# A change to a kernel

A Trainium2 kernel in Tile. Each change is traced through the code before it is run; then its result is given, and at the end why.

## The inputs

From the reference program:

~~~python
D_MODEL = 1024
BATCH = 1
SEQ = 256
DEPTH = 2
N_BRANCHES = 4
BRANCH_WIDTH = D_MODEL // N_BRANCHES
MOBA_HEADS = 4
MOBA_HEAD_DIM = BRANCH_WIDTH // MOBA_HEADS
MOBA_BLOCK = 256
MOBA_TOPK = 3
Q_BLOCK = 128
CONV_WIDTH = 3
POOL_WINDOWS = (2, 4, 8, 16)
POOL_GROUP = BRANCH_WIDTH // len(POOL_WINDOWS)
DIFF_HEADS = 4
DIFF_V_DIM = BRANCH_WIDTH // DIFF_HEADS
DIFF_QK_DIM = DIFF_V_DIM // 2
REL_BUCKETS = 32
REL_MAX_DIST = 128
N_ATTN_HEADS = MOBA_HEADS + DIFF_HEADS
N_MIX_SLICES = 10
W_IN_WIDTH = N_MIX_SLICES * BRANCH_WIDTH + N_BRANCHES * D_MODEL
D_FF_DENSE = 2816
N_EXPERTS = 8
TOP_K_EXPERTS = 2
D_FF_EXPERT = 3584
N_DENSE = (DEPTH + 1) // 2
N_MOE = DEPTH // 2
RMS_EPS = 1e-6
SUBLN_EPS = 1e-5
NEG_INF = -1e30
kernel_name = "hybrid_moba_conv_pool_diffattn_moe"
_drawn_inputs = setup_inputs
def setup_inputs(seed: int = 0) -> dict:
    key = jax.random.key(seed)
    ks = jax.random.split(key, 20)
    def nrm(k, shape, scale):
        return jax.random.normal(k, shape, jnp.float32) * scale
    return {
        "x": nrm(ks[0], (BATCH, SEQ, D_MODEL), 1.0),
        "bias_table": nrm(ks[1], (REL_BUCKETS, N_ATTN_HEADS), 0.5),
        "mix_norm_g": 1.0 + nrm(ks[2], (DEPTH, D_MODEL), 0.05),
        "w_in": nrm(ks[3], (DEPTH, D_MODEL, W_IN_WIDTH), D_MODEL ** -0.5),
        "conv_w": nrm(ks[4], (DEPTH, CONV_WIDTH, BRANCH_WIDTH), CONV_WIDTH ** -0.5),
        "pool_w": nrm(ks[5], (DEPTH, len(POOL_WINDOWS), POOL_GROUP, POOL_GROUP), POOL_GROUP ** -0.5),
        "pool_scale": 1.0 + nrm(ks[6], (DEPTH, BRANCH_WIDTH), 0.1),
        "diff_lambda": nrm(ks[7], (DEPTH, 4, DIFF_QK_DIM), 0.1),
        "diff_subln_g": 1.0 + nrm(ks[8], (DEPTH, DIFF_V_DIM), 0.05),
        "branch_proj": nrm(ks[9], (DEPTH, N_BRANCHES, BRANCH_WIDTH, D_MODEL), BRANCH_WIDTH ** -0.5),
        "w_out": nrm(ks[10], (DEPTH, D_MODEL, D_MODEL), D_MODEL ** -0.5),
        "ffn_norm_g": 1.0 + nrm(ks[11], (DEPTH, D_MODEL), 0.05),
        "dense_w1": nrm(ks[12], (N_DENSE, D_MODEL, D_FF_DENSE), D_MODEL ** -0.5),
        "dense_w3": nrm(ks[13], (N_DENSE, D_MODEL, D_FF_DENSE), D_MODEL ** -0.5),
        "dense_w2": nrm(ks[14], (N_DENSE, D_FF_DENSE, D_MODEL), D_FF_DENSE ** -0.5),
        "moe_router": nrm(ks[15], (N_MOE, D_MODEL, N_EXPERTS), D_MODEL ** -0.5),
        "moe_w1": nrm(ks[16], (N_MOE, N_EXPERTS, D_MODEL, D_FF_EXPERT), D_MODEL ** -0.5),
        "moe_w3": nrm(ks[17], (N_MOE, N_EXPERTS, D_MODEL, D_FF_EXPERT), D_MODEL ** -0.5),
        "moe_w2": nrm(ks[18], (N_MOE, N_EXPERTS, D_FF_EXPERT, D_MODEL), D_FF_EXPERT ** -0.5),
        "final_norm_g": 1.0 + nrm(ks[19], (D_MODEL,), 0.05),
    }
def setup_inputs(seed=0):
    import zlib
    import numpy as np
    out = dict(_drawn_inputs(seed))
    spreads = {}
    factors = {}
    for name, (base, spread) in spreads.items():
        noise = np.random.default_rng([zlib.crc32(name.encode()), seed]).standard_normal(out[name].shape)
        drawn = base * np.exp(spread * noise) if base else spread * noise
        out[name] = __import__('jax').numpy.asarray(drawn.astype(out[name].dtype))
    for name, factor in factors.items():
        out[name] = (out[name] * factor).astype(out[name].dtype)
    return out
~~~

## The kernel

This version passes the check below. Parts that the changes do not touch are left out, as marked.

~~~python
import math
from contextlib import ExitStack
import numpy as np
import concourse.bass as bass
import concourse.tile as tile
from concourse import mybir
F32 = mybir.dt.float32
F32R = mybir.dt.float32r
BF16 = mybir.dt.bfloat16
I32 = mybir.dt.int32
U32 = mybir.dt.uint32
AF = mybir.ActivationFunctionType
ALU = mybir.AluOpType
AX = mybir.AxisListType
PSUM = bass.MemoryType.PSUM
DRAM = bass.MemoryType.DRAM
P = 128
D = 1024
S = 256
KC = D // P
NT = S // P
DEPTH = 2
BW = 256
FF = 2816
NE = 8
FE = 3584
CHUNKS = ((0, 1024), (1024, 1024), (2048, 1024), (3072, 512))
# ... lines 28 to 34 left out
RMS_EPS = 1e-6
ROOT_D = 32.0
SUBLN_EPS = 1e-5
LAM_INIT = [0.8 - 0.6 * math.exp(-0.3 * i) for i in range(DEPTH)]
EXT = 384
RAW_BUFS = 3
SPLIT_BUFS = 3
# ... lines 42 to 48 stand in the diff
NMIX = M_CNT + 2 * S
def cap(slot):
    return SLIM if slot >= NE - NSLIM else P
def _consts():
    c = np.zeros((P, NCONST), np.float32)
    c[:, C_U:C_U + P] = np.triu(np.ones((P, P)), 1)
    c[:, C_IOTA:C_IOTA + P] = np.arange(1, P + 1)
# ... lines 56 to 58 left out
    c[:, C_CAP:C_CAP + 8] = [cap(at + 1) for at in range(NE - 1)] + [cap(0)]
    return c
def _mixer_consts():
    c = np.zeros((P, NMIX), np.float32)
    c[:, M_J:M_J + P] = np.eye(P)[::-1]
    for g, w in enumerate(POOL_WINDOWS):
# ... lines 65 to 79 left out
class Stream:
    def __init__(self, nc, split_pool, specs, raws, fine=(), whole=()):
        self.nc, self.sp, self.specs, self.raws, self.fine, self.whole = nc, split_pool, specs, raws, fine, whole
        self.freed = set()
# ... lines 84 to 86 left out
        self.nraw = 0
        self.nsplit = 0
        self.ntake = 0
    def load(self, n=1):
        for _ in range(n):
            if self.nraw == len(self.specs):
                return
# ... lines 94 to 105 stand in the diff
        t, a = self.made[self.nsplit]
        hi = self.sp.tile([P, 2048], F32R, name="whi", tag="whi")
        lo = self.sp.tile([P, 2048], F32R, name="wlo", tag="wlo")
        n = 2048 // parts
        self.open = t, a, hi, lo, [slice(q * n, (q + 1) * n) for q in range(parts)]
    def high(self, q):
        t, a, hi, lo, cols = self.open
        self.nc.scalar.copy(out=hi[:, cols[q]], in_=t[:, cols[q]])
    def low(self, q, eng=None):
        t, a, hi, lo, cols = self.open
        (eng or self.nc.vector).tensor_sub(lo[:, cols[q]], t[:, cols[q]], hi[:, cols[q]])
    def done(self):
        t, a, hi, lo, cols = self.open
        self.open = None
        self.made[self.nsplit] = (hi.rearrange("p (a b) -> p a b", a=a), lo.rearrange("p (a b) -> p a b", a=a))
        self.free(self.nsplit)
        self.nsplit += 1
        while self.nsplit in self.whole:
            self.nsplit += 1
    def free(self, i=None):
        self.freed.add(self.ntake - 1 if i is None else i)
        while self.nfree in self.freed:
            self.nfree += 1
        self.load(self.nfree + len(self.raws) - self.nraw)
    def begin(self):
        if self.open is not None or self.nsplit == len(self.specs):
            return
        self.start(4 if self.nsplit in self.fine else 1)
        for q in range(len(self.open[4])):
            self.high(q)
    def finish(self, eng=None):
        if self.open is None:
            return
        for q in range(len(self.open[4])):
            self.low(q, eng)
        self.done()
    def split(self):
        self.begin()
        self.finish()
    def ahead(self, n):
        while self.nsplit < min(self.ntake + n, len(self.specs)):
            self.split()
    def take(self, look=2):
# ... lines 149 to 152 left out
        if self.ntake - 1 in self.whole:
# ... lines 154 to 156 left out
def trunk(tc, x, bias_table, mix_norm_g, w_in, conv_w, pool_w, pool_scale, diff_lambda, diff_subln_g,
          branch_proj, w_out, ffn_norm_g, dense_w1, dense_w3, dense_w2, moe_router, moe_w1, moe_w3,
          moe_w2, final_norm_g, identity, consts, mconsts, onehot, out):
    nc = tc.nc
    ctx = ExitStack()
    with ctx:
        ctx.enter_context(tc.manual_schedule())
        cp = ctx.enter_context(tc.tile_pool(name="cp", bufs=1))
# ... lines 165 to 171 left out
        spl = ctx.enter_context(tc.tile_pool(name="spl", bufs=SPLIT_BUFS))
        np_ = ctx.enter_context(tc.tile_pool(name="np", bufs=1))
        hp = ctx.enter_context(tc.tile_pool(name="hp", bufs=1))
        sm = ctx.enter_context(tc.tile_pool(name="sm", bufs=4))
# ... lines 176 to 179 left out
        mm = nc.tensor.matmul
        def mm3(o, lhs, rhs, first, last):
            mm(o, lhsT=lhs[0], rhs=rhs[0], start=first, stop=False)
            mm(o, lhsT=lhs[0], rhs=rhs[1], start=False, stop=False)
            mm(o, lhsT=lhs[1], rhs=rhs[0], start=False, stop=last)
        def copy_act(o, i):
            nc.scalar.copy(out=o, in_=i)
        xs = cp.tile([P, NT, D], F32, name="xs")
        ident = cp.tile([P, P], F32, name="ident")
        for t in range(NT):
            for n in range(2):
                f = slice(n * 512, (n + 1) * 512)
                nc.sync.dma_start(out=xs[:, t, f], in_=x[0, t * P:(t + 1) * P, f])
# ... lines 193 to 197 left out
        mix_cols = {n: i * BW for i, n in enumerate(["qa", "ka", "va", "xb", "bb", "cb", "pc", "qd", "kd", "vd"])}
        branch_order = (2, 1, 0, 3)
        specs = []
        for l in range(DEPTH):
            specs += [win_spec(l, mix_cols[n]) for n in mix_names]
            for b in branch_order:
                gates = [win_spec(l, 10 * BW + b * D + j * 256) for j in range(4)]
                proj = [branch_proj[l, b].rearrange("(k p) n -> p k n", p=P)]
                specs += proj + gates if b == branch_order[-1] else gates + proj
            wo = w_out[l].rearrange("(k p) n -> p k n", p=P)
            specs += [wo[:, 4 * k:4 * k + 4, n * 512:(n + 1) * 512] for n in range(2) for k in range(2)]
            if l % 2 == 0:
# ... lines 210 to 213 left out
                for u in range(FF // 256 + 1):
                    if u < FF // 256:
                        specs += [up[0][u], up[1][u]]
                    if u > 0:
                        specs.append(dn[u - 1])
        st = Stream(nc, spl, specs, [(rawp, "raw")] * RAW_BUFS, range(2))
        cst = cp.tile([P, NCONST], F32, name="cst")
# ... lines 221 to 236 left out
        def small_loads(oh):
# ... lines 238 to 245 left out
            nc.gpsimd.dma_start(out=dl.rearrange("p l m d -> p (l m d)"),
                                in_=diff_lambda.rearrange("l m d -> (l m d)").partition_broadcast(P))
# ... lines 248 to 262 left out
        def new_ss():
            return sm.tile([P, 2], F32, name="ss", tag="ss")
        def split_pair(pool, shape, tag, bufs=None):
# ... lines 266 to 298 left out
        class Norm:
# ... lines 300 to 322 left out
            def low(self, t, b):
                o = self.part_of(t, b)
                nc.vector.tensor_sub(self.hT[1][o], self.h.pop((t, b)), self.hT[0][o])
# ... lines 326 to 374 left out
        def setup_bias(mx, oh):
# ... lines 376 to 382 left out
            src = bass.AP(tensor=scr.tensor, offset=scr.offset, ap=[[1, P], [EXT, 8], [1, S]])
# ... lines 384 to 419 left out
        def mixer(l, mx, nxt, mtag, spare, idle):
# ... lines 421 to 522 left out
                    on = mx.tile([P, 512], F32, name="on", tag="s2")
# ... lines 524 to 540 left out
            def pool_sums():
# ... lines 542 to 547 left out
                cn = cmx[:, M_CNT:M_CNT + 2 * S].rearrange("p (c s) -> p c s", c=2)
# ... lines 549 to 558 left out
            def pool_mm():
# ... lines 560 to 567 left out
                for c in range(2):
                    sc = vecs[:, 44 + 2 * l + c:45 + 2 * l + c]
# ... lines 570 to 582 left out
            def step():
# ... lines 584 to 602 left out
            for i in range(6):
                s = []
                s.append((lambda h=i: d_S(h)) if i < 4 else None)
                if 0 <= i - 1 < 4:
                    s.append(lambda h=i - 1: d_T(h))
                if 0 <= i - 2 < 4:
                    s.append(lambda h=i - 2: d_V(h))
                d_steps.append(s)
            d_steps.append([d_N])
            d_steps.append([None, d_NT])
            begun = nxt.first(st)
            for name in mix_names:
                w = None if begun else st.take(0)
                after = []
                if name in ("va", "vd"):
                    pt = begun.pop(0)
                    u[name] = mx.tile([P, NT, BW], F32, name=name, tag=name)
                    copy_act(u[name].rearrange("p t c -> p (t c)"), pt)
                else:
                    pt = proj_T(w)
                    p3 = pt.rearrange("p (c s) -> p c s", c=2)
                    if name == "pc":
                        copy_act(ppad[:, :, 16:], p3)
                        after.append(pool_sums)
                    elif name == "cb":
                        nc.vector.tensor_mul(upad[:, :, 2:], p3, u["xb"])
                        after.append(conv)
                    elif name == "bb":
# ... lines 631 to 633 left out
                        copy_act(y[1][0], cv)
                        nc.vector.tensor_sub(y[1][1], cv, y[1][0])
                        after.append(pool_mm)
                    else:
                        u[name] = mx.tile([P, 2, S], F32, name=name, tag=name)
                        sc = {"qa": 64 ** -0.5, "qd": 32 ** -0.5}.get(name, 1.0)
                        nc.scalar.activation(out=u[name], in_=p3, func=AF.Copy, scale=sc)
                if l == 0 and name == "vd":
                    hk[0] = setup_bias(mx, oh)
                    after.append(lambda: setup_lam(mx))
                if l == 0 and name == "kd":
                    setup_bias2(hk[0])
                step()
                for f in after:
# ... lines 648 to 653 left out
            def branch(b, w, j):
                pt = wk("bp")
                for g in range(2):
                    c = slice((2 * j + g) * P, (2 * j + g + 1) * P)
# ... lines 658 to 669 left out
            for bi, b in enumerate(branch_order[:-1]):
                tg = []
                for j in range(4):
                    tg.append(gate())
                    step()
                w = st.take(0)
                for j in range(4):
                    pt = branch(b, w, j)
                    dst = mg_at(mg, j)
                    o = dst if bi == 0 else tg[j]
                    nc.vector.scalar_tensor_tensor(out=o, in0=tg[j], scalar=1.0, in1=pt, op0=ALU.add, op1=ALU.mult)
                    if bi > 0:
                        nc.vector.tensor_add(dst, dst, tg[j])
                step()
# ... lines 684 to 688 left out
            for j in range(4):
                pt = branch(b, w, j)
                o = mx.tile([P, 512], F32, name="pj", tag="t2", bufs=5)
                copy_act(o, pt)
                pj.append(o)
            step()
            mT = split_pair(hp, [P, KC, S], mtag)
            def merged(j):
                dst, hi, lo = mg_at(mg, j), mg_at(mT[0], j), mg_at(mT[1], j)
                nc.scalar.mul(out=hi, in_=dst, mul=0.5)
                nc.vector.scalar_tensor_tensor(out=lo, in0=dst, scalar=0.5, in1=hi.bitcast(F32),
                                               op0=ALU.mult, op1=ALU.subtract)
            for j in range(4):
                g = gate()
                dst = mg_at(mg, j)
                nc.vector.scalar_tensor_tensor(out=pj[j], in0=g, scalar=1.0, in1=pj[j], op0=ALU.add, op1=ALU.mult)
                nc.vector.tensor_add(dst, dst, pj[j])
                if j < 3:
                    step()
                    idle()
                merged(j)
            step()
            return mT
        def out_proj(mT, nxt, early):
            def block(pt, w2, t, ks):
                c = slice(t * P, (t + 1) * P)
# ... lines 715 to 718 left out
            hooks = []
            for n in range(2):
                w2 = [st.take(0), st.take(0)]
                for t in range(NT):
                    pt = acc("wo")
                    for k in range(KC):
                        if n == 1 and t == 0 and k == 1:
                            nxt.scale()
                        if n == 1 and t == 0 and k == 5:
                            early.begin()
                        if n == 1 and t == 1 and k == 4:
                            early.start(4)
                            early.high(0)
                        for kk, f in hooks:
# ... lines 733 to 736 left out
                        st.ahead(2)
                    if n == 1 and t == 1:
                        nxt.close(t, n, pt, early)
                        return
                    residual(t, n, pt)
                    hooks = nxt.part(t, n)
# ... lines 743 to 749 stand in the diff
            ya = [[acc("ya") for n in range(2)] for t in range(NT)]
            gT = [None] * NU
            def up(w):
                pt = wk("ab")
                rows_T(pt, w, hT)
                return pt
            def down(i, w, t, n):
                c = slice(t * P, (t + 1) * P)
                f = slice(n * 512, (n + 1) * 512)
# ... lines 759 to 762 left out
            def g_split(g):
                gp = split_pair(fp, [P, 2, S], "g", bufs=2)
                gf = [z.rearrange("p c s -> p (c s)") for z in gp]
                copy_act(gf[0], g)
                nc.vector.tensor_sub(gf[1], g, gf[0])
                return gp
            def g_turn(g):
                pt = wk("gt")
# ... lines 771 to 800 left out
            for n in range(2):
# ... lines 802 to 805 left out
                for q in range(2):
                    st.low(2 * n + q)
            st.done()
# ... lines 809 to 817 left out
            nxt.low(0, 0)
            down(NU - 1, wl[1], 1, 1)
            nxt.close(1, 1, ya[1][1], st)
        class Route:
            def __init__(self, l, mp, gb, tag):
                self.mp, self.gb = mp, gb
# ... lines 824 to 826 left out
                self.r = sm.tile([P, NT], F32, name="rr", tag="rr", **one)
                self.lp = sm.tile([P, NT, NE], F32, name="lp", tag="lp", **one)
                self.lg = sm.tile([P, NT, NE], F32, name="lgr", tag="lgr", **one)
                self.m8 = sm.tile([P, NT, 8], F32, name="m8", tag="m8", **one)
                self.i8 = sm.tile([P, NT, 8], U32, name="i8", tag="i8", **one)
                self.fi = sm.tile([P, NT, 2], F32, name="fi", tag="fi", **one)
                self.oh = [sm.tile([P, NT, NE], F32, name=f"oh{q}", tag=f"oh{q}", **one) for q in range(2)]
                self.mkb = sm.tile([P, NT, NE], BF16, name="mkb", tag="mkb", **one)
                self.po = sm.tile([P, NT, NE], F32, name="po", tag="po", **one)
                self.sel = None
            def scale(self):
                for n in range(2):
                    nc.scalar.mul(out=self.gb[n], in_=self.gb[n], mul=ROOT_D)
            def rows(self, t, ns=range(2)):
                for n in ns:
                    f = slice(n * 512, (n + 1) * 512)
                    nc.vector.scalar_tensor_tensor(out=self.hn[:, t, f], in0=xs[:, t, f], scalar=self.r[:, t:t + 1],
                                                   in1=self.gb[n], op0=ALU.mult, op1=ALU.mult)
            def turn(self, t, n):
                pt = wk("xt")
                for k in range(4):
                    c = slice((4 * n + k) * P, (4 * n + k + 1) * P)
                    nc.tensor.transpose(pt[:, k * P:(k + 1) * P], xs[:, t, c], ident)
                xT = self.mp.tile([P, 4, P], F32, name="xT", tag="g", bufs=2)
                for q in range(2):
                    copy_act(xT[:, 2 * q:2 * q + 2, :], pt[:, q * S:(q + 1) * S].rearrange("p (k t) -> p k t", k=2))
                self.xT = xT
            def logits(self, t, n, row=None):
                pl = wk("pl")
                for k in range(4):
                    mm(pl[:, 0:NE], lhsT=self.xT[:, k, :], rhs=rt[:, 4 * n + k, :], start=k == 0, stop=k == 3)
                if row is not None:
                    self.rows(t, (n,))
                if n == 0:
                    nc.vector.tensor_copy(out=self.lp[:, t, :], in_=pl[:, 0:NE])
                else:
                    nc.vector.tensor_add(self.lg[:, t, :], pl[:, 0:NE], self.lp[:, t, :])
            def choose(self, t):
# ... lines 865 to 867 left out
                for q in range(2):
                    nc.vector.tensor_scalar(out=self.oh[q][:, t, :], in0=cst[:, C_I8:C_I8 + 8],
                                            scalar1=self.fi[:, t, q:q + 1], scalar2=None, op0=ALU.is_equal)
                nc.vector.tensor_add(self.mkb[:, t, :], self.oh[0][:, t, :], self.oh[1][:, t, :])
            def place(self, t, qs):
                if qs[0] == 0:
                    self.pp = wk("pp")
                for q in qs:
                    mm(self.pp[:, 0:NE], lhsT=upperb if q == t else onesb, rhs=self.mkb[:, q, :], start=q == 0,
                       stop=q == t)
            def placed(self, t):
                nc.vector.scalar_tensor_tensor(out=self.po[:, t, :], in0=self.pp[:, 0:NE], scalar=1.0,
                                               in1=self.mkb[:, t, :], op0=ALU.add, op1=ALU.mult)
            def select(self, place, c, base=0, ts=range(NT)):
                if ts[0] == 0:
                    self.sel = self.mp.tile([P, NT, P], F32, name="sel", tag="sel", bufs=1)
                for t in ts:
                    nc.vector.tensor_scalar(out=self.sel[:, t, :], in0=cst[:, c:c + P], scalar1=float(base),
                                            scalar2=place(t), op0=ALU.add, op1=ALU.is_equal)
                return self.sel
            def first(self, ts):
                return self.select(lambda t: self.po[:, t, 0:1], C_IOTA, 0, ts)
            def part(self, t, n):
                sumsq(t, n, self.ss[t])
                if n == 0:
                    hooks = [(3, lambda: self.turn(t, 0)), (6, lambda: self.logits(t, 0))]
                    if t == NT - 1:
                        hooks.append((6, lambda: nc.vector.tensor_mul(self.hn[:, t, 0:512], xs[:, t, 0:512], self.gb[0])))
                    return hooks
                rstd(self.ss[t], self.r[:, t:t + 1])
                def settle():
                    self.choose(t)
                    self.rows(t)
                def position():
# ... lines 902 to 908 stand in the diff
                       rhs=self.sel[:, t, :], start=t == 0 and k % 4 == 0, stop=t == NT - 1 and k % 4 == 3)
            def close(self, t, n, pt, mst):
                f = slice(0, 512)
                self.ga = ga = [acc("ga") for _ in range(2)]
                residual(t, 1, pt)
                mst.low(0)
                mst.high(1)
                mst.low(1)
                self.gather(ga, (0, 1), 0)
                sumsq(t, 1, self.ss[t])
                self.turn(t, 1)
                rstd(self.ss[t], self.r[:, t:t + 1])
                self.gather(ga, (2, 3), 0)
                self.logits(t, 1, True)
                nc.scalar.activation(out=self.hn[:, t, f], in_=self.hn[:, t, f], func=AF.Copy, scale=self.r[:, t:t + 1])
                for q in range(2, 4):
                    mst.high(q)
# ... lines 926 to 930 left out
                self.gather(ga, (7,), 0)
                self.placed(t)
                self.first(range(t, t + 1))
                for q in range(2, 4):
                    mst.low(q)
                mst.done()
# ... lines 937 to 944 stand in the diff
            def s_(name, shape, dt=F32):
                return sm.tile(shape, dt, name=name, tag=name, bufs=1)
            gt = s_("gt", [P, NT, NE])
            ci = s_("ci", [P, 1], I32)
            pos = s_("pos", [P, NE, NT])
            gts = s_("gts", [P, NE, NT])
            def gates():
                de = s_("de", [P, NT, 1])
                nc.vector.tensor_sub(de, m8[:, :, 1:2], m8[:, :, 0:1])
                nc.vector.tensor_mul(de, de, route.r.unsqueeze(2))
                ee = s_("ee", [P, NT, 1])
                nc.scalar.activation(out=ee, in_=de, func=AF.Exp, scale=ROOT_D)
                w0 = s_("w0", [P, NT, 1])
                nc.vector.tensor_scalar_add(w0, ee, 1.0)
                nc.vector.reciprocal(w0, w0)
                w1 = s_("w1", [P, NT, 1])
                nc.vector.tensor_mul(w1, ee, w0)
                for t in range(NT):
                    nc.vector.tensor_scalar_mul(gt[:, t, :], oh[0][:, t, :], w0[:, t, :])
                    nc.vector.scalar_tensor_tensor(out=gt[:, t, :], in0=oh[1][:, t, :], scalar=w1[:, t, :],
                                                   in1=gt[:, t, :], op0=ALU.mult, op1=ALU.add)
                nc.scalar.activation(out=warm, in_=mhalf, func=AF.Silu)
            def rank():
                pp = misc("pc")
                for t in range(NT):
                    mm(pp[:, 0:NE], lhsT=onesb, rhs=route.mkb[:, t, :], start=t == 0, stop=t == NT - 1)
                cn = s_("cn", [P, NE])
                nc.vector.tensor_copy(out=cn, in_=pp[:, 0:NE])
                key = s_("key", [P, NE])
                nc.vector.scalar_tensor_tensor(out=key, in0=cn, scalar=8.0, in1=cst[:, C_KEY:C_KEY + NE],
                                               op0=ALU.mult, op1=ALU.add)
                km = s_("km", [P, 8])
                ki = s_("ki", [P, 8], U32)
                nc.vector.max(out=km, in_=key)
                nc.vector.max_index(out=ki, in_max=km, in_values=key)
                kf = s_("kf", [P, 8])
                nc.vector.tensor_copy(out=kf, in_=ki)
                ei = s_("ei", [P, 8], I32)
                nc.vector.tensor_copy(out=ei, in_=kf)
# ... lines 984 to 1004 stand in the diff
                                              skip_runtime_bounds_check_because="an index among the eight counts")
            def place(s):
                return lambda t: pos[:, (s - 1) % NE, t:t + 1]
            def share(s, t):
                return gts[:, (s - 1) % NE, t:t + 1]
            def slim(s):
                return s >= NE - NSLIM
            def select(s):
                return route.select(place(s), C_IOTA2 if slim(s) else C_IOTA)
            def sel_T(sel):
                pt = misc("st")
                for t in range(NT):
                    nc.tensor.transpose(pt[:, t * P:(t + 1) * P], sel[:, t, :], ident)
                sT = mp.tile([P, NT, P], F32R, name="sT", tag="sT", bufs=4)
                copy_act(sT, pt[:, 0:S].rearrange("p (t s) -> p t s", t=2))
                return sT
            class Tokens:
# ... lines 1022 to 1027 left out
                def part(self, b, pt=None):
                    ks = slice(4 * b, 4 * b + 4)
                    if pt is None:
                        pt = misc("ga")
                        for t in range(NT):
                            route.gather({b: pt}, range(4 * b, 4 * b + 4), t)
                    i = pt.rearrange("p (k s) -> p k s", k=4)
                    if self.slim:
                        copy_act(self.x[:, ks, :], i)
                    else:
                        copy_act(self.x[:, 0, ks, :], i)
                        nc.vector.tensor_sub(self.x[:, 1, ks, :], i, self.x[:, 0, ks, :])
                def at(self, kk):
# ... lines 1041 to 1043 left out
            def up(xg, s, i, look, hooks={}):
# ... lines 1045 to 1049 left out
                for z in range(nt):
                    w = mst.take(look)
                    for k in range(ks):
                        kk = ks * z + k
                        x = xg.at(kk)
                        if slim(s):
                            for h in range(2):
                                mm(pts[0][h * SLIM:(h + 1) * SLIM, 0:hw], lhsT=x[h], rhs=w[:, k, h * hw:(h + 1) * hw],
                                   start=kk == 0, stop=kk == KC - 1)
                        else:
                            for n, pt in enumerate(pts):
                                f = slice(n * 512, (n + 1) * 512)
                                mm3(pt, x, (w[0][:, k, f], w[1][:, k, f]), kk == 0, kk == KC - 1)
                    if slim(s):
                        mst.free()
                    for f in hooks.get(z * 4 // nt, ()):
                        f()
                return [pt[:, 0:hw] for pt in pts] if slim(s) else pts
            def silu(pa):
                g = mp.tile([P, 512], F32, name="g", tag="g", bufs=2)
                nc.scalar.activation(out=g[:, 0:pa.shape[1]], in_=pa, func=AF.Silu)
                return g[:, 0:pa.shape[1]]
            def g_T(s, gs):
                if slim(s):
                    g = gs[0]
                    n = g.shape[1]
                    pt = misc("gt")
                    for q in range(n // P):
                        nc.tensor.transpose(pt[:, q * P:(q + 1) * P], g[:, q * P:(q + 1) * P], ident)
                    gp = mp.tile([P, 1024], F32, name="gf", tag="gTh")
                    copy_act(gp[:, 0:n], pt[:, 0:n])
                    return gp
                gp = split_pair(mp, [P, 1024], "gT")
                for n, g in enumerate(gs):
                    pt = misc("gt")
                    f = slice(n * 512, (n + 1) * 512)
                    for q in range(4):
                        nc.tensor.transpose(pt[:, q * P:(q + 1) * P], g[:, q * P:(q + 1) * P], ident)
                    copy_act(gp[0][:, f], pt)
                    nc.vector.tensor_sub(gp[1][:, f], pt, gp[0][:, f])
                return gp
            def down(yp, gp, s, i, look, hooks={}):
                half = CHUNKS[i][1] // 2 // P
                for z in range(half):
                    w = mst.take(look)
                    first, last = i == 0 and z == 0, i == len(CHUNKS) - 1 and z == half - 1
                    if slim(s):
                        for n in range(2):
                            f = slice(n * 512, (n + 1) * 512)
                            for h in range(2):
                                mm(yp[n][h * SLIM:(h + 1) * SLIM, :], lhsT=gp[:, z * P + h * SLIM:z * P + (h + 1) * SLIM],
                                   rhs=w[:, h, f], start=first, stop=last)
                        mst.free()
                    else:
                        for k in range(2):
                            c = slice((z + k * half) * P, (z + k * half + 1) * P)
                            for n in range(2):
                                f = slice(n * 512, (n + 1) * 512)
                                mm3(yp[n], (gp[0][:, c], gp[1][:, c]), (w[0][:, k, f], w[1][:, k, f]),
                                    first and k == 0, last and k == 1)
                    for f in hooks.get(z * 4 // half, ()):
                        f()
            def y_split(yp, n):
                ys = split_pair(mp, [P, 512], "ys")
                copy_act(ys[0], yp[n])
                nc.vector.tensor_sub(ys[1], yp[n], ys[0])
                return ys
            def scatter(s, ys, sT, n):
                f = slice(n * 512, (n + 1) * 512)
                for t in range(NT):
                    pt = misc("sc")
                    mm(pt, lhsT=sT[:, t, :], rhs=ys[0], start=True, stop=False)
                    mm(pt, lhsT=sT[:, t, :], rhs=ys[1], start=False, stop=True)
                    o = xs[:, t, f]
                    nc.vector.scalar_tensor_tensor(out=o, in0=pt, scalar=share(s, t), in1=o, op0=ALU.mult, op1=ALU.add)
            def overflow(s):
                base = cap(s)
                sel = route.select(place(s), C_IOTA, base)
# ... lines 1128 to 1132 left out
                over = spl.tile([P, 2, D], F32, name="over", tag="wlo")
                two = spl.tile([P, 4, 512], F32, name="two", tag="wlo")
                yo = over[:, 0, :]
                xo = over[:, 1, :].rearrange("p (k s) -> p k s", k=KC)
                for b in range(2):
                    pt = wk("go")
                    for t in range(NT):
                        route.gather({b: pt}, range(4 * b, 4 * b + 4), t)
                    nc.vector.tensor_copy(out=xo[:, 4 * b:4 * b + 4, :], in_=pt.rearrange("p (c s) -> p c s", c=4))
                for i in range(FE // 512):
                    ab = []
                    for w_ in (moe_w1, moe_w3):
                        pt = wk("uo")
                        for z in range(2):
                            t_ = spl.tile([P, 2048], F32, name="wo_", tag="whi")
# ... lines 1148 to 1150 left out
                            for k in range(4):
                                mm(pt, lhsT=xo[:, 4 * z + k, :], rhs=wv[:, k, :], start=z == 0 and k == 0,
                                   stop=z == 1 and k == 3)
                        ab.append(pt)
# ... lines 1155 to 1157 left out
                    pt = wk("gt")
# ... lines 1159 to 1161 left out
                    for z in range(2):
                        t_ = spl.tile([P, 2048], F32, name="wo_", tag="whi")
# ... lines 1164 to 1167 left out
                        for n in range(2):
                            f = slice(n * 512, (n + 1) * 512)
                            pt = wk("yo")
                            for k in range(2):
                                q = 2 * z + k
                                mm(pt, lhsT=go[:, q * P:(q + 1) * P], rhs=wv[:, k, f], start=k == 0, stop=k == 1)
# ... lines 1174 to 1177 left out
                for t in range(NT):
                    for n in range(2):
                        f = slice(n * 512, (n + 1) * 512)
                        pt = wk("sc")
                        mm(pt, lhsT=so[:, t * P:(t + 1) * P], rhs=yo[:, f], start=True, stop=True)
                        o = xs[:, t, f]
                        nc.vector.scalar_tensor_tensor(out=o, in0=pt, scalar=share(s, t), in1=o,
                                                       op0=ALU.mult, op1=ALU.add)
# ... lines 1186 to 1191 stand in the diff
                return psm.tile([P, 512], F32, name=name, tag="mi")
            gates()
            sel = route.sel
            sT = [None] * NE
            yps = [None] * NE
            ys = None
            prev = None
            last = len(CHUNKS) - 1
            def down_(prev, gp, hooks):
                nonlocal ys
                o = prev[0]
                if prev[1] == 0:
                    yps[o] = [psm.tile([P, 512], F32, name="y", tag=f"y{n}", bufs=1) for n in range(2)]
                down(yps[o], gp, o, prev[1], 2, hooks)
# ... lines 1206 to 1218 stand in the diff
                                overflow(o)
                    pa = up(xg, s, i, 2)
# ... lines 1221 to 1233 stand in the diff
                            scatter(o, ys, sT[o], 0)
                            ys = y_split(yps[o], 1)
                        hooks = {1: [half], 3: [lambda o=before: scatter(o, ys, sT[o], 1)]}
                    pb = up(xg, s, i, 2, hooks)
                    for g_, p_ in zip(g, pb):
                        nc.vector.tensor_mul(g_, g_, p_)
                    hooks = {}
                    if after is not None and i == 2:
                        sel = select(after)
                    if after is not None and i == last:
                        xg = Tokens(after)
                        hooks = {q: [lambda q=q: xg.part(q)] for q in range(2)}
                    if prev is not None:
                        down_(prev, gp, hooks)
                    prev = (s, i, g)
            e = ORDER[-1]
            gp = g_T(e, prev[2])
            ss = [new_ss() for _ in range(NT)]
# ... lines 1252 to 1273 stand in the diff
                                                   op0=ALU.mult, op1=ALU.add)
# ... lines 1275 to 1284 stand in the diff
                nc.scalar.activation(out=xt[:, t, 0:512], in_=xt[:, t, 0:512], func=AF.Copy, scale=rs[t])
                nc.vector.scalar_tensor_tensor(out=xt[:, t, 512:1024], in0=xs[:, t, 512:1024], scalar=rs[t],
                                               in1=gb[1], op0=ALU.mult, op1=ALU.mult)
                for n in range(2):
                    f = slice(n * 512, (n + 1) * 512)
                    nc.sync.dma_start(out=out[0, t * P:(t + 1) * P, f], in_=xt[:, t, f])
# ... lines 1291 to 1293 left out
        def moe_stream():
            def ups(w_, s, i, z):
                c0, cw = CHUNKS[i]
                a = 2048 // cw
                return lambda: of_expert(w_, s).rearrange("o (k p) n -> p (o k) n", p=P)[:, a * z:a * (z + 1), c0:c0 + cw]
            def downs(s, i, z):
                c0, cw = CHUNKS[i]
                half = cw // 2
# ... lines 1302 to 1308 stand in the diff
            specs, whole = [], set()
            work = [(s, i) for s in ORDER for i in range(len(CHUNKS))]
            def put(s, aps):
                if s >= NE - NSLIM:
                    whole.update(range(len(specs), len(specs) + len(aps)))
                specs.extend(aps)
            for n in range(len(work) + 1):
                if n < len(work):
                    s, i = work[n]
                    for w_ in (moe_w1, moe_w3):
                        put(s, [ups(w_, s, i, z) for z in range(KC * CHUNKS[i][1] // 2048)])
                if n > 0:
# ... lines 1321 to 1327 stand in the diff
            prec.close()
            raw3 = ctx.enter_context(tc.tile_pool(name="raw3", bufs=RAW3_BUFS, side="right", reuse_waits="tile"))
            mst = moe_stream()
            mst.raws += [(raw3, "raw")] * RAW3_BUFS
            mst.load()
        def nothing():
# ... lines 1334 to 1336 left out
        for l in range(DEPTH):
            here, there = tags[l % 2], tags[1 - l % 2]
            last = l == DEPTH - 1
            with tc.tile_pool(name=f"mx{l}", bufs=1) as mx:
                mT = mixer(l, mx, nxt, there, spare if last else nothing,
                           (lambda: mst.load(min(1, RAW3_BUFS - mst.nraw))) if last else nothing)
            if l % 2 == 0:
                with tc.tile_pool(name=f"fp{l}", bufs=1) as fp:
# ... lines 1345 to 1348 left out
            else:
                with (tc.tile_pool(name="mp", bufs=1, reuse_waits="tile") as mp,
                      tc.tile_pool(name="raw2", bufs=RAW2_BUFS, reuse_waits="tile") as raw2):
                    gb = []
                    for n in range(2):
                        gb.append(mp.tile([P, 512], F32, name="gb", tag=("gTh", "gTl")[n]))
                        nc.gpsimd.dma_start(out=gb[n], in_=ffn_norm_g[l, n * 512:(n + 1) * 512].partition_broadcast(P))
                    mst.raws += [(raw2, "raw")] * RAW2_BUFS + [(hp, here + "l")] + [(rawp, "raw")] * RAW_BUFS
                    mst.load(len(mst.raws) - mst.nraw)
                    route = Route(l, mp, gb, here)
                    out_proj(mT, route, mst)
                    moe(l, mp, raw2, there, mst, route, ranks)
_INS = ["x", "bias_table", "mix_norm_g", "w_in", "conv_w", "pool_w", "pool_scale", "diff_lambda", "diff_subln_g",
        "branch_proj", "w_out", "ffn_norm_g", "dense_w1", "dense_w3", "dense_w2", "moe_router", "moe_w1", "moe_w3",
        "moe_w2", "final_norm_g"]
def kernel(**inputs):
# ... lines 1365 to 1369 left out
    for name, a in named:
        arrays[f"in_{name}_dram"] = a
        args.append(nc.dram_tensor(f"in_{name}_dram", a.shape, mybir.dt.from_np(a.dtype), kind="ExternalInput").ap())
    args.append(nc.dram_tensor("out_0_dram", (1, S, D), F32, kind="ExternalOutput").ap())
# ... lines 1374 to 1377 left out
~~~

## The check

Each version is built for the chip and then run in the instruction-level simulator with its race detector on. The run must end, and the outputs must be finite and agree with the reference within bounds. A version can fail by a data race, a semaphore race, a deadlock, NaN or inf, wrong values, a read of memory that it has not written, or a refusal by the build. The simulator fills memory that was never written with NaN and refuses most reads of bytes that still belong to an earlier tile. Tile gives a tile its slot at its first write; tiles of one tag take their slots in the order in which the code first writes them, while other ready work may be reordered; a deadlock over slots is found when the kernel is built.

## Change 1, to the kernel above

~~~diff
--- before.py
+++ after.py
@@ -42,7 +42,6 @@
 RAW2_BUFS = 5
 RAW3_BUFS = 3
 NRAW = RAW3_BUFS + RAW2_BUFS + 1 + RAW_BUFS
-FINE = 2
 C_U, C_IOTA, C_IOTA2, C_I8, C_KEY, C_CAP = 0, 128, 256, 384, 392, 400
 NCONST = 408
 M_J, M_CNT = 0, 128
@@ -94,12 +93,17 @@
             ap = self.specs[self.nraw]
             ap = ap() if callable(ap) else ap
             pool, tag = self.raws[self.nraw % len(self.raws)]
-            a = ap.shape[1]
             t = pool.tile([P, 2048], F32, name="raw", tag=tag)
-            tv = t.rearrange("p (a b) -> p a b", a=a)
-            step = max(1, a // 4) if self.nraw in self.fine else a
-            for q in range(0, a, step):
-                self.nc.sync.dma_start(out=tv[:, q:q + step, :], in_=ap[:, q:q + step, :])
+            if isinstance(ap, list):
+                a = len(ap)
+                for q, piece in enumerate(ap):
+                    self.nc.sync.dma_start(out=t[:, q * 2048 // a:(q + 1) * 2048 // a], in_=piece)
+            else:
+                a = ap.shape[1]
+                tv = t.rearrange("p (a b) -> p a b", a=a)
+                step = max(1, a // 4) if self.nraw in self.fine else a
+                for q in range(0, a, step):
+                    self.nc.sync.dma_start(out=tv[:, q:q + step, :], in_=ap[:, q:q + step, :])
             self.made.append((t, a))
             self.nraw += 1
     def start(self, parts):
@@ -743,7 +747,7 @@
                     if n == 0 and t == 0:
                         st.ahead(1)
                     if n == 1 and t == 0:
-                        early.finish(nc.gpsimd)
+                        early.finish()
         def dense_ffn(fp, now, nxt):
             hT = now.hT
             NU = FF // 256
@@ -902,7 +906,7 @@
                     self.place(t, (0,))
                     self.placed(t)
                     self.first(range(t, t + 1))
-                return [(1, lambda: self.turn(t, 1)), (3, lambda: self.logits(t, 1)), (4, settle), (6, position)]
+                return [(1, lambda: self.turn(t, 1)), (3, lambda: self.logits(t, 1)), (4, settle), (7, position)]
             def gather(self, ga, ks, t):
                 for k in ks:
                     mm(ga[k // 4][:, (k % 4) * P:(k % 4 + 1) * P], lhsT=self.hn[:, t, k * P:(k + 1) * P],
@@ -937,8 +941,6 @@
                 mst.start(4)
                 for q in range(4):
                     mst.high(q)
-                    mst.low(q, nc.gpsimd)
-                mst.done()
                 self.gather(ga, range(KC), t)
         def moe(l, mp, raw2, xtag, mst, route, ranks):
             hn, m8, oh = route.hn, route.m8, route.oh
@@ -984,21 +986,25 @@
                 who = s_("who", [P, NE, NE])
                 nc.vector.tensor_tensor(out=who, in0=cst[:, C_I8:C_I8 + NE].unsqueeze(1).to_broadcast([P, NE, NE]),
                                         in1=kf.unsqueeze(2).to_broadcast([P, NE, NE]), op=ALU.is_equal)
-                for src, dst in ((route.po, pos), (gt, gts)):
+                def by_slot(dst, src):
+                    of = sm.tile([P, NE, NE], F32, name="of", tag="of", bufs=2)
+                    nc.vector.tensor_mul(of, who, src.unsqueeze(1).to_broadcast([P, NE, NE]))
+                    nc.vector.tensor_reduce(out=dst, in_=of, axis=AX.X, op=ALU.add)
+                def places():
                     for t in range(NT):
-                        of = sm.tile([P, NE, NE], F32, name="of", tag="of", bufs=2)
-                        nc.vector.tensor_mul(of, who, src[:, t, :].unsqueeze(1).to_broadcast([P, NE, NE]))
-                        nc.vector.tensor_reduce(out=dst[:, :, t], in_=of, axis=AX.X, op=ALU.add)
-                of = sm.tile([P, NE, NE], F32, name="of", tag="of", bufs=2)
-                nc.vector.tensor_mul(of, who, cn.unsqueeze(1).to_broadcast([P, NE, NE]))
-                cs = s_("cs", [P, NE])
-                nc.vector.tensor_reduce(out=cs, in_=of, axis=AX.X, op=ALU.add)
-                nc.vector.tensor_sub(cs, cs, cst[:, C_CAP:C_CAP + NE])
-                cf = s_("cf", [P, 1])
-                nc.vector.tensor_reduce(out=cf, in_=cs, axis=AX.X, op=ALU.max)
-                nc.vector.tensor_scalar_max(cf, cf, 0.0)
-                nc.vector.tensor_copy(out=ci, in_=cf)
-                return ei
+                        by_slot(pos[:, :, t], route.po[:, t, :])
+                def shares():
+                    for t in range(NT):
+                        by_slot(gts[:, :, t], gt[:, t, :])
+                def beyond():
+                    cs = s_("cs", [P, NE])
+                    by_slot(cs, cn)
+                    nc.vector.tensor_sub(cs, cs, cst[:, C_CAP:C_CAP + NE])
+                    cf = s_("cf", [P, 1])
+                    nc.vector.tensor_reduce(out=cf, in_=cs, axis=AX.X, op=ALU.max)
+                    nc.vector.tensor_scalar_max(cf, cf, 0.0)
+                    nc.vector.tensor_copy(out=ci, in_=cf)
+                return ei, (places, shares, beyond)
             def numbers(ei):
                 for s in range(1, NE):
                     ranks[s] = nc.values_load(ei[0:1, s - 1:s], engines=[mybir.EngineType.SP], min_val=0, max_val=NE - 1,
@@ -1186,6 +1192,9 @@
             xg = Tokens(ORDER[0])
             for b in range(2):
                 xg.part(b, route.ga[b])
+            for q in range(4):
+                mst.low(q)
+            mst.done()
             psac.close()
             psm = ctx.enter_context(tc.tile_pool(name="psm", bufs=2, space=PSUM, reuse_waits="tile"))
             def misc(name):
@@ -1206,13 +1215,15 @@
                 if prev[1] == last:
                     ys = y_split(yps[o], 0)
             gb = None
+            ones = s_("ones", [1, P])
+            nc.vector.memset(ones, ROOT_D)
             for at, s in enumerate(ORDER):
                 before = ORDER[at - 1] if at > 0 else None
                 after = ORDER[at + 1] if at + 1 < NE else None
                 for i in range(len(CHUNKS)):
-                    if after is None and i == last:
+                    if after is None and i == 1:
                         gb = mp.tile([P, D], F32, name="gb", tag="gTl")
-                        nc.sync.dma_start(out=gb, in_=final_norm_g.partition_broadcast(P))
+                        nc.sync.dma_start(out=gb[0:1, :], in_=final_norm_g.partition_broadcast(1))
                         top = nc.values_load(ci[0:1, 0:1], min_val=0, max_val=S)
                         with tc.If(top > 0):
                             for o in range(NE):
@@ -1221,13 +1232,22 @@
                     if prev is not None:
                         gp = g_T(prev[0], prev[2])
                     g = [silu(p_) for p_ in pa]
+                    hooks = {}
                     if at == 0 and i == 0:
-                        ei = rank()
+                        ei, (places, shares, beyond) = rank()
+                        hooks = {2: [places]}
+                    if at == 0 and i == 1:
+                        hooks = {0: [shares], 2: [beyond]}
                     if at == 0 and i == 2:
                         numbers(ei)
-                    hooks = {}
                     if i == 1:
                         sT[s] = sel_T(sel)
+                    if after is None and i == 2:
+                        for n in range(2):
+                            f = slice(n * 512, (n + 1) * 512)
+                            pt = misc("gb")
+                            mm(pt, lhsT=ones, rhs=gb[0:1, f], start=True, stop=True)
+                            copy_act(gb[:, f], pt)
                     if before is not None and i == 1:
                         def half(o=before):
                             nonlocal ys
@@ -1252,22 +1272,19 @@
             yp = yps[e]
             xt = hp.tile([P, NT, D], F32, name="xt", tag=xtag + "h")
             gb = [gb[:, n * 512:(n + 1) * 512] for n in range(2)]
-            nc.scalar.mul(out=gb[1], in_=gb[1], mul=ROOT_D)
             def last_down(n):
                 w = mst.take(0)
                 for q in range(2):
                     for h in range(2):
                         mm(yp[n][h * SLIM:(h + 1) * SLIM, :], lhsT=gp[:, q * P + h * SLIM:q * P + (h + 1) * SLIM],
-                           rhs=w[:, 2 * h + q, :], start=False, stop=q == 1)
+                           rhs=w[:, 2 * q + h, :], start=False, stop=q == 1)
             def last_scatter(n):
                 f = slice(n * 512, (n + 1) * 512)
-                yf = mp.tile([P, 512], F32, name="yf", tag=("ysh", "ysl")[n])
-                copy_act(yf, yp[n])
-                sc = []
-                for t in range(NT):
-                    pt = misc("sc")
-                    mm(pt, lhsT=sT[e][:, t, :].bitcast(F32), rhs=yf, start=True, stop=True)
-                    sc.append(pt)
+                ys = y_split(yp, n)
+                sc = [misc("sc") for t in range(NT)]
+                for z in range(2):
+                    for t in range(NT):
+                        mm(sc[t], lhsT=sT[e][:, t, :], rhs=ys[z], start=z == 0, stop=z == 1)
                 for t in range(NT):
                     o = xs[:, t, f]
                     nc.vector.scalar_tensor_tensor(out=o, in0=sc[t], scalar=share(e, t), in1=o,
@@ -1275,10 +1292,9 @@
                     sumsq(t, n, ss[t])
             last_down(0)
             last_scatter(0)
+            last_down(1)
             for t in range(NT):
-                nc.vector.scalar_tensor_tensor(out=xt[:, t, 0:512], in0=xs[:, t, 0:512], scalar=ROOT_D, in1=gb[0],
-                                               op0=ALU.mult, op1=ALU.mult)
-            last_down(1)
+                nc.vector.tensor_mul(xt[:, t, 0:512], xs[:, t, 0:512], gb[0])
             last_scatter(1)
             rs = [rstd(ss[t]) for t in range(NT)]
             for t in range(NT):
@@ -1302,7 +1318,8 @@
                 def ap():
                     w = of_expert(moe_w2, s)[:, c0:c0 + cw, :]
                     if s == ORDER[-1] and i == len(CHUNKS) - 1:
-                        return w.rearrange("o (a p) n -> p (o a) n", p=P)[:, :, z * 512:(z + 1) * 512]
+                        w = w.rearrange("o (a p) n -> p (o a) n", p=P)[:, :, z * 512:(z + 1) * 512]
+                        return [w[:, a, :] for a in (0, 2, 1, 3)]
                     r0 = z * P
                     return w.rearrange("o (a r) n -> r (o a) n", r=half)[r0:r0 + P]
                 return ap
@@ -1321,7 +1338,7 @@
                     s, i = work[n - 1]
                     put(s, [downs(s, i, z) for z in range(CHUNKS[i][1] // 2 // P)])
             early = {k + z * NRAW for k in (3, 4) for z in range(2)}
-            return Stream(nc, spl, specs, [], early | set(range(len(specs) - FINE, len(specs))), whole)
+            return Stream(nc, spl, specs, [], early, whole)
         mst = None
         def spare():
             nonlocal mst
~~~

### Trace

1. The hunks, in the diff's order.
- `FINE` and the `fine` range for the last two specs go.
- `Stream.load` accepts a list of pieces, each filling `2048 // a` columns of the `raw` tile.
- `early.finish()` runs on Vector instead of GpSimd.
- The `position` hook moves from k=6 to k=7.
- `close` keeps only `high` for its last split. The four `low` calls and `done` move to `moe`, before `psac.close()`.
- `rank` is cut into `places`, `shares` and `beyond`; these write `pos`, `gts`, `ci`, with tag `of` bufs=2.
- `ones` [1,128] is new. The `gb` load, `top` and the `tc.If` overflow block move from `i == last` (3) to `i == 1` of the last slot.
- `gb` loads one row, which a matmul spreads over the partitions at i=2 through tag `mi`.
- `last_down` reads `w[:, 2 * q + h, :]`; `last_scatter` uses `y_split` and two `misc("sc")`.
- The final multiply becomes `tensor_mul`.

2. List loading. For the last chunk, `[w[:, a, :] for a in (0, 2, 1, 3)]` gives four [128,512] pieces into columns 0, 512, 1024 and 1536. `made` records a=4, so the view is [P,4,512]. The old index was block 2h+q. The new one reads position 2q+h: (q0,h0) is position 0, block 0; (q0,h1) is position 1, block 2; (q1,h0) is position 2, block 1; (q1,h1) is position 3, block 3. The blocks agree.

3. Deferred `low`. Does anything take from `mst` while it is open? `close` ends with `gather`. `moe` then runs `xg.part(b, route.ga[b])` and `mst.low(q)` for q=0..3 before `mst.done()`, and the printed takes are in `up` and `down`, later. `high` for each q was already issued, so `lo = t - hi` reads written bytes. The removed GpSimd calls become Vector calls on SBUF operands, which are legal.

4. `position` at k=7: KC is 8, so k=7 is reached. The hooks at 4 (`settle`) and 7 keep their order, and `mkb` is written by `choose` before `place` reads it.

5. Split `rank`. At at=0, i=0, `hooks = {2: [places]}` runs inside `up` for `pb`; `pos` is next read by `select(after)` at i=2. `shares` and `beyond` run at i=1; `gts` is first read by `scatter` at the next slot's i=1, and `ci` by the values load at the last slot. The `before` branch replaces `hooks` only when at>0, where no rank hook exists. Each read has an earlier writer.

6. `gb` in tag `gTl` at i=1. `ORDER[-1]` is handled as slim in `last_down`, so its `g_T` takes only tag `gTh`. The last full-width `gTl` tile belongs at latest to the previous slot's chunk 3, whose `g_T` and `down_` run at the last slot's i=0. The slot is released by work that stands before i=1.

7. The broadcast. `lhsT=ones` [1,128] and `rhs=gb[0:1, f]` [1,512] give a [128,512] PSUM output, exactly one 2 KiB bank. Row 0 of each half is overwritten after its own matmul read it. `ones` holds `ROOT_D`, so the removed `ROOT_D` factors are replaced, and `rs[t]` completes the norm.

8. The overflow block at i=1 of the last slot. Order of code in that trip: `gb` tile; `with tc.If(top > 0)`; `overflow(o)` for o=0..7; `pa = up(xg, s, i, 2)`; `g_T`; `silu`; then `if i == 1: sT[s] = sel_T(sel)`. `overflow` starts with `sel = route.select(place(s), C_IOTA, base)`, and for ts[0]==0 `select` does `self.sel = self.mp.tile([P, NT, P], F32, name="sel", tag="sel", bufs=1)`. Which tile is the moe-level `sel` at that moment? It was made by `sel = select(after)` at the previous slot's i=2 and gathered by `xg.part` at its i=3. It still has two readers to come: the transposes in `sel_T(sel)`, which read `sel[:, t, :]` after the If in this same trip.

9. Does another slot or name close it? The tag has one slot. `overflow` assigns its own local `sel`, so the outer name still means the old tile, and no printed line turns it before the If. At the earlier slots nothing comes between `select(after)` at i=2, `Tokens` at i=3 and `sel_T` at the next i=1. In the version before, the If stood at i=3 of the last slot, two trips after `sel_T`, so the old tile had no readers left.

10. Run by hand. In the If, Vector's first `tensor_scalar` into the new `sel` must get the slot. The slot is freed when the old tile's last accessor, a TensorE transpose in `sel_T`, has completed. That transpose stands after the If. Can it be scheduled ahead? The If is a discrete unit and its inside and outside do not interleave. The context also runs under `tc.manual_schedule()`. Moreover the `misc("st")` tile of tag `mi` is first written after `g_T`'s `misc("gt")`, and that stands after the If too. So the select inside waits for a transpose behind the block, and the transpose waits for the block. The branch not being taken at run time does not help: slots are settled at the build, for the code inside as well.

11. Remaining places. `last_scatter` holds two `sc` tiles in tag `mi` with bufs=2; accumulation per tile starts at z=0 and stops at z=1. `y_split` reuses `ysh`/`ysl`, whose earlier reader `scatter(o, ys, sT[o], 1)` is already issued. `go` and `so` of `overflow` are left out; nothing is inferred from them.

12. Weighing. The weight order, the broadcast and the split `rank` hold. The one fault is the earlier overflow block: it claims the single `sel` slot before the last slot's `sel_T` has read the old tile. That circular wait is independent of data and timing, so the build is expected to report a deadlock over slots.

Verdict before the run: it deadlocks (chance of passing: 9 in 100).

### Result

The version deadlocked.

~~~text
DeadlockException: Deadlock detected!
Tile sel_11551 (needed by I-11550, BassTileConditionalBlock from kernel.py::1228) is waiting for a slot of tag 'sel' (without tag= or offset=, a tile's tag is its name) of pool 'mp' (bufs=1); all of that tag's slots are held by sel_11183.
If the tiles on a line above must be live at the same time, raise bufs= for their tag or give some of them another tag.
  line 1391, in kernel: with tile.TileContext(nc) as tc:
~~~

## Trying a fix

Steps 8 to 10 found it: `sel_11551` is the overflow block's tile, wanted by the conditional block I-11550 at line 1228; `sel_11183`, holding the bufs=1 slot of `mp`, still awaits `sel_T`. The If belongs at i=2, after `sel_T`; the row load can stay at i=1.

~~~diff
--- before.py
+++ after.py
@@ -1225,4 +1225,5 @@
                         gb = mp.tile([P, D], F32, name="gb", tag="gTl")
                         nc.sync.dma_start(out=gb[0:1, :], in_=final_norm_g.partition_broadcast(1))
+                    if after is None and i == 2:
                         top = nc.values_load(ci[0:1, 0:1], min_val=0, max_val=S)
                         with tc.If(top > 0):
~~~

At i=2 the transposes of `sel_T` and both scatters of the previous slot precede the If, so `sel`, `ysh` and `ysl` have no later reader of an old tile; `after` is None, so no selection follows. The block meets nearly the state it met at i=3 in the passing kernel. `top` follows `beyond`. No tile is added. Left-out lines of `overflow`, and the one-row broadcast, remain the risk. Chance of passing: 85 in 100.

The patched version passed the check.

The run confirms that with the If after `sel_T` the slot order builds and the outputs pass, though the patched version was not run on a chip. The patch cures the fault for the check. It gives up the overflow block's place at i=1, while the one-row load stays there. The run does not test the broadcast or the other hunks singly; whether `top > 0` held in it is not shown.

## Why change 1 failed

In a tag with one slot, every reader of a tile must run before the first write of the next tile. Here that write lies in a conditional block, which is ordered as one unit, so a reader of the old tile outside the block must run before the whole block. The limit comes from `bufs=1` in `select`, the order from the code of the trip, which `tc.manual_schedule()` keeps on each engine. Before the change the If stood at `i == last`, that is 3, two trips after `sel_T(sel)`, and this protected the same lines.

On a chip. The build stops while the instructions are being ordered, so no program exists and nothing reaches a chip.

The trace in hindsight. The forecast before the run was right. Step 8 decided it by finding two readers of the old `sel` behind the If, and step 10 closed the circle.

Step 3 says "the printed takes are in `up` and `down`"; `last_down` also prints `w = mst.take(0)`, likewise after `mst.done()`.

Step 9 says "nothing comes between"; read literally that is false, since `up`, `g_T` and `down_` run there. The true fact is that no printed line there claims another `sel` tile.

The patched version keeps the piecewise weight load, the deferred `low`, the split `rank` and the broadcast by matmul. Its pass shows that together they meet this check, but no run tested one of them alone. Step 4 rested partly on left-out loop lines of `out_proj`.

To carry over. When a block that makes a tile is moved earlier and all slots of that tag are held, list the readers of the tile whose slot it must take. Check that each stands before the block or can still be ordered ahead of it, even where the block is a conditional that may not be taken.
